# A change to a kernel

A Trainium2 kernel in raw Bass. Each change is traced through the code before it is run; then its result is given, and at the end why.

## The inputs

From the reference program:

~~~python
D_MODEL = 1024
BATCH = 1
SEQ = 512
DEPTH = 2
EPS = 1e-6
MLA_HEADS = 4
MLA_NOPE = 128
MLA_ROPE = 64
MLA_V = 128
MLA_Q_RANK = 384
MLA_KV_RANK = 256
MLA_ROPE_BASE = 10000.0
Q_BLOCK = 128
GLA_HEADS = 4
GLA_DK = 32
GLA_DV = 64
GLA_GATE_RANK = 16
GLA_GATE_NORM = 16.0
GLA_CHUNK = 64
RET_HEADS = 4
RET_DK = 32
RET_DV = 64
RET_CHUNK = 64
RET_ROPE_BASE = 10000.0
D_MIX = MLA_HEADS * MLA_V + GLA_HEADS * GLA_DV + RET_HEADS * RET_DV
IN_SIZES = (MLA_Q_RANK, MLA_KV_RANK, MLA_ROPE,
            GLA_HEADS * GLA_DK, GLA_HEADS * GLA_DK, GLA_HEADS * GLA_DV, GLA_GATE_RANK, GLA_HEADS * GLA_DV,
            RET_HEADS * RET_DK, RET_HEADS * RET_DK, RET_HEADS * RET_DV, RET_HEADS * RET_DV)
D_IN = sum(IN_SIZES)
D_FF = 2816
CONV_W = 3
DEPTH_2 = 1
HEAD_DIM = 64
BRANCH_WIDTH = D_MODEL // 2
A_GROUPS = ((128, 1), (512, 4), (2048, 16))
A_HEADS = BRANCH_WIDTH // HEAD_DIM
B_HEADS = BRANCH_WIDTH // HEAD_DIM
B_KV_HEADS = B_HEADS // 4
M_HEADS = 4
N_MEM = 256
def setup_inputs(seed=0):
    out = dict(first_inputs(seed))
    for name, value in second_inputs(seed + 1).items():
        if name != "x":
            out[name + "_2"] = value
    return out
def setup_inputs(seed=0):
    import zlib
    import numpy as np
    out = dict(_drawn_inputs(seed))
    spreads = {}
    factors = {'mla_q_norm': 3.836,
     'gla_b_gate': 8.0,
     'gla_out_norm': 7.28,
     'ret_out_norm': 7.267,
     'ffn_norm': 2.8,
     'ffn_conv_b': 3.773,
     'q_norm_2': 8.0,
     'k_norm_2': 8.0,
     'g_mem_2': 4.842}
    for name, (base, spread) in spreads.items():
        noise = np.random.default_rng([zlib.crc32(name.encode()), seed]).standard_normal(out[name].shape)
        drawn = base * np.exp(spread * noise) if base else spread * noise
        out[name] = __import__('jax').numpy.asarray(drawn.astype(out[name].dtype))
    for name, factor in factors.items():
        out[name] = (out[name] * factor).astype(out[name].dtype)
    return out
~~~

## The kernel

This version passes the check below. Parts that the changes do not touch are left out, as marked.

~~~python
import math
from collections import defaultdict
from contextlib import ExitStack
from functools import partial
import numpy as np
import concourse.bass as bass
from concourse import mybir
F32 = mybir.dt.float32
F32R = mybir.dt.float32r
BF16 = mybir.dt.bfloat16
U8 = mybir.dt.uint8
ALU = mybir.AluOpType
ACT = mybir.ActivationFunctionType
AX = mybir.AxisListType
P = 128
S = 512
NT = S // P
D = 1024
# ... lines 19 to 29 left out
RES = 4
# ... lines 31 to 33 left out
M_HEADS, N_MEM = 4, 256
# ... lines 35 to 102 left out
def build(nc, A, out, PER):
    ctx = ExitStack()
    sems = {}
    def sem(name):
        if name not in sems:
            sems[name] = ctx.enter_context(nc.semaphore(name))
        return sems[name]
    with ctx:
# ... lines 111 to 137 left out
        def at(name, kib, shape, dt=F32):
            n = int(np.prod(shape[1:])) * (4 if dt in (F32, F32R) else 2)
            assert (kib + H_KIB) * 1024 + n <= room, (name, kib, n, room)
            return nc.alloc_sbuf_tensor_at(name, shape, dt, offset=ARENA + int((kib + H_KIB) * 1024))
        h_hi, h_lo = at("h_hi", -32, [P, KD, S], F32R), at("h_lo", -16, [P, KD, S], F32R)
# ... lines 143 to 177 left out
        x_in = at("x_in", 52, [P, NT, D])
# ... lines 179 to 193 left out
        win_in = at("win_in", 72, [P, RES, 768])
        win = at("win", 40, [P, RES, 768], BF16)
        sgates = [at("sgate_a", 40, [P, 4, S]), at("sgate_b", 56, [P, 4, S])]
        sgates.append(sgates[1])
        y_br = at("y_br", 64, [P, 2, S])
# ... lines 199 to 205 stand in the diff
        km = at("km", 32, [P, M_HEADS, N_MEM])
        vm = at("vm", 36, [P, 2, S])
        mem_t = at("mem_t", 64, [P, KD, N_MEM])
        g_row = at("g_row", 32, [P, D])
        o_br = at("o_br", 72, [P, NT, S])
        rms_x = at("rms_x", 86, [P, S])
        prob2, prob2_t = at("prob2", 80, [P, 2, 768]), at("prob2_t", 86, [P, 2, 768])
        prob_m, prob_mt = at("prob_m", 88, [P, 2, N_MEM]), at("prob_mt", 90, [P, 2, N_MEM])
        out_sb = at("out_sb", 72, [P, RES, D])
        y_tok = at("y_tok", -16, [P, RES, D])
# ... lines 216 to 224 left out
        ps = ctx.enter_context(nc.psum_tensor("ps", [P, 8, 512], F32))
# ... lines 226 to 229 left out
        def upto(eng, name, k=None):
            k = count[name] if k is None else k
            return layer[eng] * PER.get(name, 0) + CREDIT.get(name, 0) + k
        def tick(name, by=1):
            count[name] += by
            return by
# ... lines 236 to 239 left out
        def wsrc(name, l, c0, n, k0=0, k=None):
# ... lines 241 to 263 left out
        def two(name, c0, n=256, k0=0, k=None):
# ... lines 265 to 294 left out
        C2_GA = C2_BQ + 3
# ... lines 296 to 315 left out
        def mla_groups():
            groups = []
            for no, t in enumerate(MLA_ORDER):
                insts = []
                for h in range(HEADS):
                    L, lo = (t + 1) * P, 64 * (h % 2)
                    q0 = t * P
                    score = [(0, L, qn[:, h, q0:q0 + P], kn[:, h, 0:L], True, False),
# ... lines 324 to 326 left out
                    insts.append(Inst(L, score, (q0, causal) if no < 2 else None, [v_mla[:, k, h * P:h * P + P] for k in range(t + 1)],
# ... lines 328 to 330 left out
        class Pair:
            def __init__(self, score, mask, pv):
                self.score, self.mask, self.pv = score, mask, pv
                self.width = len(pv[0]) * P
        def a_pairs():
            pairs = []
            for hp in range(A_HEADS // 2):
                buf = qk[:, hp % 2]
                for r in range(RES):
                    own = slice(r * P, r * P + P)
                    score = [(0, S, lambda lo, b=buf, o=own: (b[lo:lo + 64, 0, o], b[lo:lo + 64, 1, :]))]
                    for gi in (1, 2):
                        score.append((S + (gi - 1) * P, P,
                                      lambda lo, b=buf, o=own, g=gi: (b[lo:lo + 64, 2 * g, o], b[lo:lo + 64, 2 * g + 1, o])))
                    pv = []
                    for e in range(2):
                        vcol = lambda gi: slice((gi * A_HEADS + 2 * hp + e) * HD, (gi * A_HEADS + 2 * hp + e + 1) * HD)
                        pv.append([av[:, c, vcol(0)] for c in range(RES)] + [av[:, r, vcol(1)], av[:, r, vcol(2)]])
                    pairs.append(Pair(score, win[:, r, :], pv))
            return pairs
        def b_pairs():
            pairs = []
# ... lines 353 to 359 stand in the diff
        A_BANKS = lambda p, e: 4 + 2 * e
        B_BANKS = lambda p, e: 4 + 2 * (p % 2) + e
        def m_groups():
            groups = []
            for r in range(RES):
                insts = []
                for h in range(M_HEADS):
                    score = [(0, N_MEM, q_m[:, h, r * P:r * P + P], km[:, h, :], True, True)]
                    insts.append(Inst(N_MEM, score, None, [vm[:, c, h * P:h * P + P] for c in range(2)], h * P, P))
# ... lines 369 to 378 left out
        def wide_ps(bank, n):
            if n <= S:
                return ps[:, bank, 0:n]
            return ps[:, bank:bank + 2, :].rearrange("p b n -> p (b n)")[:, 0:n]
        def att_pe(pe, groups, probs, probs_t, fill={}, lead=None, ready=None, paired=False):
# ... lines 384 to 388 left out
            def scores(i):
                for c0, n, lhs, rhs, a, b in insts[i].score:
                    ins = pe.matmul(score_ps(banks, i, c0, n), lhs, rhs, start=a, stop=b)
                ins.then_inc(sem("score"), tick("score"))
            def first_part(i):
                c0, n, lhs, rhs, a, b = insts[i].score[0]
                pe.matmul(score_ps(banks, i, c0, n), lhs, rhs, start=a, stop=b)
            def second_parts(i):
                for j in (i, i + 1):
                    c0, n, lhs, rhs, a, b = insts[j].score[1]
                    ins = pe.matmul(score_ps(banks, j, c0, n), lhs, rhs, start=a, stop=b and len(insts[j].score) == 2)
                    if len(insts[j].score) == 2:
                        ins.then_inc(sem("score"), tick("score"))
                for j in (i, i + 1):
                    if len(insts[j].score) == 3:
                        c0, n, lhs, rhs, a, b = insts[j].score[2]
                        pe.matmul(score_ps(banks, j, c0, n), lhs, rhs, start=a, stop=b).then_inc(sem("score"), tick("score"))
# ... lines 406 to 452 left out
        def att_act(act, groups, pr, pt, fill={}, lead=None):
# ... lines 454 to 456 left out
            def copy(i):
                n = len(insts[i].pv) * P
                act.wait_ge(sem("pt_done"), upto(act, "pt_done", base + i + 1))
                act.activation(pt[:, i % 2, 0:n], wide_ps(T_BANK, n), ACT.Copy).then_inc(sem("pt_copied"), tick("pt_copied"))
# ... lines 461 to 477 left out
        def att_dve(dve, groups, fill={}, early={}):
# ... lines 479 to 493 left out
            for i, it in enumerate(insts):
                dve.wait_ge(sem("score"), upto(dve, "score", base + i + 1))
# ... lines 496 to 507 left out
                if i - 2 in fill:
                    fill[i - 2]()
                if i % size == 1 and i > 1:
                    norm(i // size - 1)
            norm(len(groups) - 1)
            for i in (len(insts) - 2, len(insts) - 1):
                if i in fill:
# ... lines 515 to 534 stand in the diff
                pe.wait_ge(sem("p_exp"), upto(pe, "p_exp", i + 1))
                if i:
                    pe.wait_ge(sem("pt_copied"), upto(pe, "pt_copied", i))
                if e == 0 and p and p % RES == 0:
                    pe.wait_ge(sem("norm_kept"), upto(pe, "norm_kept", hbase + p // RES))
                for k in range(len(pairs[p].pv[e])):
                    c = k * P
                    ins = pe.transpose(ps[:, T_BANK + c // 512, c % 512:c % 512 + P], probs[:, e, c:c + P], ident)
                ins.then_inc(sem("pt_done"), tick("pt_done"))
            def values(p):
# ... lines 545 to 548 left out
                n = len(pairs[p].pv[0])
                for k in range(n):
                    for e in range(2):
                        ins = pe.matmul(ps[64 * e:64 * e + 64, O_BANK, r * P:r * P + P], pairs[p].pv[e][k],
                                        probs_t[:, e, k * P:k * P + P], start=(k == 0), stop=(k == n - 1))
                ins.then_inc(sem("pair_pv"), tick("pair_pv"))
            def factor(h):
                pe.wait_ge(sem("pair_inv"), upto(pe, "pair_inv", hbase + h + 1))
                for r in range(RES):
                    ins = pe.transpose(ps[:, T_BANK, r * P:r * P + P], inv[:, r * P:r * P + P], ident)
# ... lines 559 to 580 left out
        def pair_act(act, pairs, bank, pr, pt, norm, fill={}, lead=None, between=False):
# ... lines 582 to 589 left out
            def copy(p, e):
                n = pairs[p].width
                act.wait_ge(sem("pt_done"), upto(act, "pt_done", base + 2 * p + e + 1))
                act.activation(pt[:, e, 0:n], wide_ps(T_BANK, n), ACT.Copy).then_inc(sem("pt_copied"), tick("pt_copied"))
                act.wait_ge(sem("pt_copied"), upto(act, "pt_copied"))
            def keep_norm(h):
# ... lines 596 to 598 left out
                act.activation(norm[:], ps[:, T_BANK, :], ACT.Copy).then_inc(sem("norm_kept"), tick("norm_kept"))
# ... lines 600 to 624 left out
        def pair_dve(dve, pairs, bank, inv, norm, fill={}):
            base, hbase = att_base["dve"], att_base["dve_pair"]
            def reduce(p, e):
# ... lines 628 to 630 left out
                dve.wait_ge(sem("score"), upto(dve, "score", i + 1))
                if pairs[p].mask is not None:
                    dve.tensor_tensor(part, part, pairs[p].mask, ALU.add).then_inc(sem("masked"), tick("masked"))
# ... lines 634 to 676 left out
        def norm_stat(pe, sums, tile, bank):
            pe.wait_ge(sem("sq_joined"), upto(pe, "sq_joined", sums))
            pe.matmul(ps[:, bank, 0:tile.shape[-1]], ones[:, :], tile, start=True, stop=True).then_inc(sem("stat"), tick("stat"))
# ... lines 680 to 682 left out
        def norm_factor(act, first, bank, dim, dst, bias=eps):
            act.wait_ge(sem("stat"), upto(act, "stat", first + 1))
            n = dst.shape[-1]
            act.activation(dst, ps[:, bank, 0:n], ACT.Ln, bias=bias[:, 0:1], scale=1.0 / dim).then_inc(sem("log_ms"), tick("log_ms"))
# ... lines 687 to 694 left out
        def parts_act(act, first, hi, fulls, start=0, raw=False, after={}):
            for k, t in enumerate(hi, start):
                act.wait_ge(sem("h_full"), upto(act, "h_full", first + k + 1))
# ... lines 698 to 703 left out
        def parts_dve(dve, first, full, hi, lo, fulls, after={}):
# ... lines 705 to 707 left out
                dve.tensor_tensor(lo[k], fulls[k % 2], hi[k].bitcast(F32), ALU.subtract).then_inc(sem("h_lo"), tick("h_lo"))
                dve.wait_ge(sem("h_lo"), upto(dve, "h_lo"))
# ... lines 710 to 716 left out
        def normed(dve, tiles, gain, factor, stat_no):
            def full(k, dst):
                if k == 0:
                    dve.wait_ge(sem("rms"), upto(dve, "rms", stat_no + 1))
                dve.scalar_tensor_tensor(dst, tiles[k], gain[:, k:k + 1], factor, ALU.mult, ALU.mult).then_inc(sem("h_full"), tick("h_full"))
                dve.wait_ge(sem("h_full"), upto(dve, "h_full"))
            return full
        def product(pe, dst, lhs, rhs, order, first=True, last=True, ready=None):
            for j, k in enumerate(order):
                (lh, ll), (rh, rl) = lhs(k), rhs(k)
                if ready is not None:
                    pe.wait_ge(sem("h_lo"), upto(pe, "h_lo", ready + j + 1))
# ... lines 729 to 732 left out
        def features(pe, slot, half, K, hi, lo, bank, cols=P, n=S, k0=0, first=True, last=True, ready=None, order=None):
# ... lines 734 to 737 left out
        def two_tiles(pe, slot, K, hi, lo, banks, widths, ready, order=None, before={}, turn=None):
            wh, wl = slot_view(w_hi, slot, K), slot_view(w_lo, slot, K)
            order = order or range(K)
            for j, k in enumerate(order):
                for i in before.get(j, ()):
                    turn(i)
                pe.wait_ge(sem("h_lo"), upto(pe, "h_lo", ready + j + 1))
                for half in range(2):
                    c, dst = slice(half * P, half * P + widths[half]), ps[0:widths[half], banks[half], :]
                    last = j == len(order) - 1
# ... lines 748 to 766 left out
        def tokens(pe, slot, half, K, hi, lo, bank, tiles=(0, 1), c0=0, n=256, ready=None):
            wh, wl = slot_view(w_hi, slot, K), slot_view(w_lo, slot, K)
            for j, t in enumerate(tiles):
                ins = product(pe, ps[:, bank, j * n:j * n + n],
                              lambda k: (hi[:, k, t * P:t * P + P], lo[:, k, t * P:t * P + P]),
                              lambda k: (wh[:, k, c0:c0 + n], wl[:, k, c0:c0 + n]), range(K),
                              ready=ready if j == 0 else None)
            return ins
        SLOT_A = [(0, 0, 1, 2, 2, 3, 4, 4, 5, 6, 6, 7), range(8, 20), range(20, 32),
# ... lines 776 to 787 left out
        FILL_M = {k: k for k in range(16)}
# ... lines 789 to 800 left out
        PART = {"q": 0, "kv": 3, "y": 5, "ffn": 13}
# ... lines 802 to 812 left out
        def _(sp):
# ... lines 814 to 822 left out
            def rotated_keys():
# ... lines 824 to 827 left out
                sp.wait_ge(sem("h_lo"), upto(sp, "h_lo", PART["q"] + 3))
# ... lines 829 to 866 left out
            def swap_halves(hp, j, t):
                n = 6 * hp + j
                sp.wait_ge(sem("tile_copied"), upto(sp, "tile_copied", t + 1))
                if n > 3:
                    sp.wait_ge(sem("roped"), upto(sp, "roped", n - 3))
                for b in range(4):
                    sp.dma_start(swapped[32 * b:32 * b + 32, (n + 2) % 4], qk[32 * (b ^ 1):32 * (b ^ 1) + 32, hp % 2, j]).then_inc(
                        sem(f"swapped{n % 4}"), 16)
            for c, (K, parts) in enumerate(second):
                if c == C2_MA:
                    sp.wait_ge(sem("pair_pv"), upto(sp, "pair_pv", PAIRS))
                    sp.dma_start(late[:], A["c_late"]).then_inc(sem("late_loaded"), 16)
                if c == C2_GB:
                    sp.wait_ge(sem("h_lo"), upto(sp, "h_lo", 12))
                    sp.dma_start(mem_in[:], A["mem_2"][0].rearrange("(t p) d -> p t d", p=P)).then_inc(sem("mem_loaded"), 16)
                if c == C2_MM + 1:
                    sp.wait_ge(sem("o_norm"), upto(sp, "o_norm", RES))
                    sp.dma_start(g_row[:], A["g_post_2"].to_broadcast([P, D])).then_inc(sem("g_row_loaded"), 16)
                load(c, c % 2, parts, K)
                if c == C2_V + 1:
                    sp.wait_ge(sem("stat"), upto(sp, "stat", 2))
                    sp.dma_start(a_cos[:], A["c_arope"][:, 0]).then_inc(sem("rope_loaded"), 16)
# ... lines 889 to 891 left out
                for hp in range(4):
                    first = C2_QK + 3 * hp if hp else 0
                    for i in range(3):
                        if c == first + 2 + i + (i if hp == 0 else 0):
                            for j in (2 * i, 2 * i + 1):
                                swap_halves(hp, j, 2 * first + j)
            for r in range(RES):
                dst = out[0].rearrange("(n r) d -> r n d", r=RES)[r]
                for half in range(2):
                    cols = slice(half * 512, half * 512 + 512)
# ... lines 902 to 907 left out
        def _(pool):
# ... lines 909 to 924 left out
                                       A[name][0].rearrange("(p k) -> p k", k=1)).then_inc(sem("init_g"), 16)
            for l in range(DEPTH):
                layer[pool] = l
                pool.wait_ge(sem("tile_copied"), upto(pool, "tile_copied", 2 * C_UQ + 1))
                for j in range(2):
# ... lines 930 to 935 stand in the diff
                pe.wait_ge(sem("w_split"), upto(pe, "w_split", c + 1))
            def bank_free(t):
                if not isinstance(t, int) or t > 3:
                    pe.wait_ge(sem("tile_copied"), upto(pe, "tile_copied", t - 3))
            def tile(t, K, hi, lo, kind="f", width=P, **kw):
# ... lines 941 to 944 left out
                if kind == "f":
                    ins = features(pe, c % 2, half, K, hi, lo, t % 4, width, **kw)
                else:
                    ins = tokens(pe, c % 2, half, K, hi, lo, t % 4, (2 * half, 2 * half + 1))
# ... lines 949 to 962 left out
            with pe.Fori(0, DEPTH) as l:
                layer[pe] = l
                att_base.update(pe=0, pe_o=0)
                def pairs(q, k, banks, heads=range(4)):
# ... lines 967 to 1005 left out
                for t in range(2 * CH_Z):
# ... lines 1007 to 1015 left out
                    elif t == 2:
# ... lines 1017 to 1019 left out
                        features(pe, 1, 0, KD, h_hi, h_lo, 2, first=False, order=range(5, KD)).then_inc(sem("tile_done"), tick("tile_done"))
# ... lines 1021 to 1042 left out
                pe.wait_ge(sem("h_lo"), upto(pe, "h_lo", PART["q"] + 3))
                for t in range(2 * C_UQ, 2 * C_UKV):
                    tile(t, 3, cq_hi[:, 0:3], cq_lo[:, 0:3])
                pe.wait_ge(sem("h_lo"), upto(pe, "h_lo", PART["kv"] + 2))
# ... lines 1047 to 1058 left out
                pe.wait_ge(sem("roped"), upto(pe, "roped", 3))
                def ret_pairs(first):
                    if not first:
                        pe.wait_ge(sem("roped"), upto(pe, "roped", 5))
# ... lines 1063 to 1072 left out
                def turn_y(j):
# ... lines 1074 to 1077 left out
                    if j in (1, 2):
                        pe.wait_ge(sem("h_lo"), upto(pe, "h_lo", PART["y"] + j))
# ... lines 1080 to 1097 left out
                def out_linear(m, *js):
                    split_ready(C_OUT)
                    pe.wait_ge(sem("o_copied"), upto(pe, "o_copied", 4))
                    for j in js:
                        pe.wait_ge(sem("h_lo"), upto(pe, "h_lo", PART["y"] + (j + 1 if m == 0 else 4)))
                        out_part(m, j)
                att_pe(pe, mla_groups(), prob, prob_t, paired=True, fill={
# ... lines 1105 to 1107 left out
                    lead=last_values, ready=values_kept)
# ... lines 1109 to 1117 left out
                for first in (0, 2):
                    for j in range(4, KD):
                        if first == 0:
                            pe.wait_ge(sem("h_lo"), upto(pe, "h_lo", PART["y"] + j + 1))
# ... lines 1122 to 1133 left out
                def up_tile(i, s, half):
# ... lines 1135 to 1138 left out
                    features(pe, s, half, KD, h_hi, h_lo, 2 * s + half,
                             ready=PART["ffn"] if s + half == 0 else None).then_inc(sem("tile_done"), 1)
# ... lines 1141 to 1151 left out
                with pe.Fori(0, 2) as i:
                    for q in range(2):
                        for part, K in enumerate(DOWN_K):
# ... lines 1155 to 1157 left out
                            for half in range(2):
                                if part == 0:
                                    pe.wait_ge(sem("tile_copied"), upto(pe, "tile_copied", T_DOWN + 4 * i + 2 * q + half - 3))
                                features(pe, j % 2, half, K, hid_hi, hid_lo, 2 * q + half, k0=8 * part,
                                             first=part == 0, last=part == 2).then_inc(sem("tile_done"), tick("tile_done"))
# ... lines 1163 to 1199 left out
            def merge_tile(c0, k, first, part=None):
                if k % 4 == 2:
                    pe.wait_ge(sem("h_lo"), upto(pe, "h_lo", first + 4))
# ... lines 1203 to 1218 left out
            pair_pe(pe, a_pairs(), A_BANKS, 1, prob2, prob2_t, inv_a,
                    fill=slots(*[(SLOT_A[hp][2 * j + part], partial(next_tile, hp, j, part))
                                 for hp in range(4) for j in range(6) for part in range(2)]),
                    lead=partial(tile2, 2 * C2_V + 11, "t"), ready=values_copied, roped={RES * hp: 6 * hp + 6 for hp in range(4)})
# ... lines 1223 to 1229 left out
            tile2(2 * C2_GA + 1)
            def turn_b(j):
                pe.wait_ge(sem("h_norm"), upto(pe, "h_norm", j + 1))
                if j == 4:
                    pe.wait_ge(sem("roped"), upto(pe, "roped", 25))
                pe.matmul(ps[:, 4 + j % 4, :], swap32, q_b[:, j, :], start=True, stop=True).then_inc(sem("rot"), tick("rot"))
# ... lines 1236 to 1241 left out
            tile2(2 * C2_GA + 2)
            turn_b(4)
            tile2(2 * C2_GA + 3)
            pe.wait_ge(sem("roped"), upto(pe, "roped", 29))
            for j in range(2):
                ins = pe.matmul(ps[:, 6 + j, :], late[:, j * P:j * P + P], q_b[:, 4, :], start=True, stop=True)
            ins.then_inc(sem("k_spread"), tick("k_spread"))
            merge_tile(C2_MA, 0, 8)
            pe.wait_ge(sem("k_b"), upto(pe, "k_b", 2))
# ... lines 1251 to 1256 stand in the diff
            for k in range(KD):
                if k > 3:
                    pe.wait_ge(sem("mem_t"), upto(pe, "mem_t", k - 3))
                for t in range(2):
                    ins = pe.transpose(ps[:, 4 + k % 4, t * P:t * P + P], mem_in[:, t, k * P:k * P + P], ident)
# ... lines 1262 to 1269 left out
            pe.wait_ge(sem("h_lo"), upto(pe, "h_lo", 20))
            for j in range(3):
                chunk2(C2_KV + j, "f" if j < 2 else "m", hi=mem_hi, lo=mem_lo, n=N_MEM)
            def last_memory():
                chunk2(C2_KV + 3, "m", hi=mem_hi, lo=mem_lo, n=N_MEM)
# ... lines 1275 to 1277 left out
            pe.wait_ge(sem("h_lo"), upto(pe, "h_lo", 24))
            att_pe(pe, m_groups(), prob_m, prob_mt, lead=last_memory, ready=memory_kept,
                   fill={i: partial(merge_tile, C2_MB, k, 20) for i, k in FILL_M.items()})
# ... lines 1281 to 1284 left out
            def turn_x(j):
                if j == 0:
                    pe.wait_ge(sem("x_normed"), upto(pe, "x_normed", KD))
                    pe.wait_ge(sem("h_lo"), upto(pe, "h_lo", 28))
# ... lines 1289 to 1299 left out
            def out_piece(p):
# ... lines 1301 to 1306 left out
                own = slice(r * P, r * P + P)
# ... lines 1308 to 1312 left out
            for k in range(KD):
                pe.wait_ge(sem("h_lo"), upto(pe, "h_lo", 28 + k + 1))
                for r in range(RES):
                    dst, own = ps[:, piece_bank(r), 0:256], slice(r * P, r * P + P)
# ... lines 1317 to 1326 left out
        def _(act):
# ... lines 1328 to 1334 left out
            def high(c, slot, K, loaded):
                n = K * 256
                act.wait_ge(sem(f"w_loaded{slot}"), upto(act, f"w_loaded{slot}", 16 * loaded))
                act.activation(w_hi[:, slot, 0:n], w_raw[:, slot, 0:n], ACT.Copy).then_inc(sem("w_high"), 1)
            act.dma_start(norm_in[0:8], A["attn_norm"].rearrange("l (k p) -> k l p", p=P)).then_inc(sem("init_norm"), 16)
            act.preload_act_table_set("natural_log_exp_and_others")
            for l in range(DEPTH):
                act.wait_ge(sem("gains_turned"), l + 1)
                act.activation(gains[:, l, 0:8], ps[:, l, 0:8], ACT.Copy).then_inc(sem("init_gains"), 1)
            def high_start(slot):
                act.wait_ge(sem(f"w_loaded{slot}"), 32)
                act.activation(w_hi[:, slot], w_raw[:, slot], ACT.Copy).then_inc(sem("w_high"), 1)
            for k in range(KD):
# ... lines 1348 to 1350 left out
                act.activation(x_t[:, k], ps[:, MAIN + k % 4, :], ACT.Copy).then_inc(sem("init_xt"), 1)
# ... lines 1352 to 1368 left out
            with act.Fori(0, DEPTH) as l:
# ... lines 1370 to 1375 left out
                act.activation(gains[:, :, 8:G_N], ps[:, 5, 0:DEPTH * P].rearrange("p (l n) -> p l n", l=DEPTH)[:, :, 8:G_N],
                               ACT.Copy).then_inc(sem("gains_kept"), tick("gains_kept"))
# ... lines 1378 to 1382 left out
                def lin_turned(no, dst, bank):
                    act.wait_ge(sem("kd_turned"), upto(act, "kd_turned", no + 1))
                    act.activation(dst[:], ps[:, bank, :].rearrange("p (t n) -> p t n", t=NT), ACT.Copy).then_inc(sem("kd_t"), tick("kd_t"))
                    act.wait_ge(sem("kd_t"), upto(act, "kd_t"))
                def lin_copy(no, dst, banks, halves=(0, 1)):
                    for b in halves:
                        act.wait_ge(sem("o_lin"), upto(act, "o_lin", 2 * no + b + 1))
                        act.activation(dst[:, 2 * b:2 * b + 2], ps[:, banks[b], :].rearrange("p (t n) -> p t n", t=2),
                                       ACT.Copy).then_inc(sem("o_copied"), tick("o_copied"))
# ... lines 1392 to 1416 left out
                act.activation(stats[:, 120:124], ps[:, 7, 0:NT], ACT.Copy).then_inc(sem("tok_kept"), tick("tok_kept"))
# ... lines 1418 to 1434 left out
                for t in range(3, 2 * CH_Z):
# ... lines 1436 to 1452 left out
                    if t == 15:
                        act.activation(spare[:, 4:5], eps[:], ACT.Copy).then_inc(sem("held_act"), tick("held_act"))
# ... lines 1455 to 1457 left out
                        act.activation(spare[:, 4:5], eps[:], ACT.Copy).then_inc(sem("held_act"), tick("held_act"))
# ... lines 1459 to 1481 left out
                def high_y(j):
                    k = Y_ORDER[j]
                    act.wait_ge(sem("y_turned"), upto(act, "y_turned", j + 1))
                    act.activation(y_hi[:, k], ps[:, Y_BANKS[j], :], ACT.Copy, scale=col(G_OUT + k, 1)).then_inc(sem("h_hi"), tick("h_hi"))
# ... lines 1486 to 1494 left out
                att_act(act, mla_groups(), prob, prob_t, fill={
# ... lines 1496 to 1499 left out
                    lead=last_values)
# ... lines 1501 to 1503 left out
                for m in range(KD):
# ... lines 1505 to 1509 left out
                    act.activation(h_hi[:, m], x_t[:, m], ACT.Copy, scale=col(G_FFN + m, 1)).then_inc(sem("h_hi"), tick("h_hi"))
                    act.wait_ge(sem("h_hi"), upto(act, "h_hi"))
                norm_factor(act, 3, STAT_BANK, D, rms_f[:])
                act.activation(spare[:, 4:5], eps[:], ACT.Copy).then_inc(sem("held_act"), tick("held_act"))
                act.preload_act_table_set("silu_and_others")
                with act.Fori(0, KF // 2) as i:
                    for s in range(2):
# ... lines 1517 to 1529 left out
                        act.activation(hid_hi[:, bass.ds(f, 1), :].rearrange("p a n -> p (a n)"), b_sb[:], ACT.Copy).then_inc(sem("hid_hi"), 1)
# ... lines 1531 to 1560 left out
            def high2(c):
                if c < len(second):
# ... lines 1563 to 1565 left out
                    for q in range(2):
                        act.activation(w_hi[:, slot, q * n:q * n + n], w_raw[:, slot, q * n:q * n + n],
                                       ACT.Copy).then_inc(sem("w_high"), 1)
# ... lines 1569 to 1576 left out
            def branch_parts(first):
                parts_act(act, first, [gt_hi[:, k] for k in range(4)], fulls2)
# ... lines 1579 to 1597 left out
            pair_act(act, a_pairs(), A_BANKS, prob2, prob2_t, norm_a, between=True, lead=partial(copy_values, 11),
                     fill=slots(*[(SLOT_A[hp][2 * j + 1], partial(copy_qk, hp + 1, j) if hp < 3 else partial(copy_b, j))
                                  for hp in range(4) for j in range(6)]))
            act.wait_ge(sem("pair_pv"), upto(act, "pair_pv", PAIRS))
            norm_sq(act, tiles_of(q_b), tiles_of(sq_b))
# ... lines 1603 to 1607 left out
            for k in range(2):
                copy2(2 * C2_GA + k, sgates[0][:, k], func=ACT.Silu)
            act.wait_ge(sem("v_turned"), 1)
            act.activation(v_b[:], ps[:, T_BANK, :].rearrange("p (t n) -> p t n", t=NT), ACT.Copy).then_inc(sem("v_kept"), 1)
            act.wait_ge(sem("v_kept"), 1)
            parts_act(act, 8, [gt_hi[:, k] for k in (0, 1)], fulls2)
            copy2(2 * C2_GA + 2, sgates[0][:, 2], func=ACT.Silu)
# ... lines 1615 to 1624 stand in the diff
            for k in range(2):
                copy2(2 * C2_GB + k, sgates[1][:, k], False, func=ACT.Silu)
            for k in range(KD):
                act.wait_ge(sem("mem_turned"), upto(act, "mem_turned", k + 1))
                if k == 0:
                    act.wait_ge(sem("merged"), upto(act, "merged", 8))
                act.activation(mem_t[:, k], ps[:, 4 + k % 4, 0:N_MEM], ACT.Copy).then_inc(sem("mem_t"), tick("mem_t"))
# ... lines 1632 to 1638 left out
            norm_factor(act, 7, STAT_BANK, D, rms_a[:, 0:N_MEM])
# ... lines 1640 to 1642 left out
            branch_parts(20)
# ... lines 1644 to 1658 left out
            def merged_high(k):
                act.wait_ge(sem("merged"), upto(act, "merged", 16 + k + 1))
                act.activation(h2_hi[:, k], merged[:, k], ACT.Copy).then_inc(sem("h_hi"), tick("h_hi"))
                act.wait_ge(sem("h_hi"), upto(act, "h_hi"))
            for k in range(16):
                merge_copy(2, C2_MM, k)
                if 4 <= k < 12:
                    j = k - 4
                    act.wait_ge(sem("x_turned"), upto(act, "x_turned", j + 1))
                    act.activation(out_sb[:, j // 2, j % 2 * 512:j % 2 * 512 + 512], ps[:, 4 + j % 4, :],
                                   ACT.Copy).then_inc(sem("x_kept"), tick("x_kept"))
# ... lines 1670 to 1675 left out
            def token_factor(r):
                act.wait_ge(sem("sq_bias"), upto(act, "sq_bias", r + 1))
                act.activation(sq_col[r], sq_part(3, r), ACT.Ln, bias=sq_col[r], scale=1.0 / D).then_inc(sem("log_ms"), tick("log_ms"))
# ... lines 1679 to 1690 left out
        def _(dve):
# ... lines 1692 to 1701 left out
            def split_low(c, slot, K):
# ... lines 1703 to 1705 left out
                dve.tensor_tensor(w_lo[:, slot, 0:n], w_raw[:, slot, 0:n], w_hi[:, slot, 0:n].bitcast(F32),
                                  ALU.subtract).then_inc(sem("w_split"), 1)
            layer[dve] = 0
            dve.wait_ge(sem("init_gains"), DEPTH)
            for k in range(KD):
# ... lines 1711 to 1717 left out
                dve.scalar_tensor_tensor(h_lo[:, k], src, gain, h_hi[:, k].bitcast(F32), ALU.mult,
                                         ALU.subtract).then_inc(sem("raw_lo"), 1)
# ... lines 1720 to 1739 left out
            def rope(z, rot, cos, sin, dst, t):
# ... lines 1741 to 1744 left out
                dve.tensor_tensor(dst, dst, t, ALU.add).then_inc(sem("roped"), tick("roped"))
                dve.wait_ge(sem("roped"), upto(dve, "roped"))
            with dve.Fori(0, DEPTH) as l:
# ... lines 1748 to 1751 left out
                hi, lo = [h_hi[:, k] for k in range(KD)], [h_lo[:, k] for k in range(KD)]
# ... lines 1753 to 1756 left out
                def evict(t, dst, scale=None):
# ... lines 1758 to 1760 left out
                    rows = dst.shape[0]
# ... lines 1762 to 1939 left out
                                             ALU.subtract).then_inc(sem("h_lo"), tick("h_lo"))
                    dve.wait_ge(sem("h_lo"), upto(dve, "h_lo"))
# ... lines 1942 to 1963 left out
                                             ALU.subtract).then_inc(sem("h_lo"), tick("h_lo"))
                    dve.wait_ge(sem("h_lo"), upto(dve, "h_lo"))
# ... lines 1966 to 1986 left out
                with dve.Fori(0, KF // 2) as i:
                    for s in range(2):
# ... lines 1989 to 2010 left out
                        dve.tensor_tensor(hid_lo[:, bass.ds(f, 1), :].rearrange("p a n -> p (a n)"), b_sb[:],
                                                       hid_hi[:, bass.ds(f, 1), :].rearrange("p a n -> p (a n)").bitcast(F32),
                                                       ALU.subtract).then_inc(sem("hid_lo"), 1)
# ... lines 2014 to 2018 left out
                with dve.Fori(0, 2) as i:
                    for q in range(2):
                        for part in range(2):
                            split_low(C_DOWN + 6 * i + 3 * q + part + 2, (3 * q + part) % 2, DOWN_K[(part + 2) % 3])
                        for half in range(2):
# ... lines 2024 to 2036 left out
                            dve.scalar_tensor_tensor(one(h_lo), one(x_t), g[:, bass.ds(G_NEXT + m, 1)], one(h_hi).bitcast(F32),
                                                     ALU.mult, ALU.subtract).then_inc(sem("raw_lo"), 1)
# ... lines 2039 to 2056 left out
            def classed(k, dst):
                if k == 0:
                    dve.wait_ge(sem("rms"), upto(dve, "rms", 1))
                dve.scalar_tensor_tensor(by_row(dst), by_class(x_t[:, k]), col(G_NEXT + k, 1), by_class(rms_x[:]), ALU.mult,
                                         ALU.mult).then_inc(sem("h_full"), tick("h_full"))
                dve.wait_ge(sem("h_full"), upto(dve, "h_full"))
# ... lines 2063 to 2073 left out
            parts_dve(dve, 0, classed, [h2_hi[:, k] for k in range(KD)], [h2_lo[:, k] for k in range(KD)], fulls3,
                      after={1: partial(split2, 2), 4: scaled_and_split})
# ... lines 2076 to 2082 left out
            def branch_parts(b, c0, first, after={}):
                def gated(k, dst):
                    dve.wait_ge(sem("tile_copied"), upto(dve, "tile_copied", 2 * c0 + k + 1))
                    if b < 2:
                        src = o_br[:, k, :]
                    else:
                        dve.wait_ge(sem("o_turned"), upto(dve, "o_turned", k + 1))
                        src = ps[:, 4 + k, :]
                    dve.tensor_tensor(dst, src, sgates[b][:, k], ALU.mult).then_inc(sem("h_full"), tick("h_full"))
                    dve.wait_ge(sem("h_full"), upto(dve, "h_full"))
                parts_dve(dve, first, gated, [gt_hi[:, k] for k in range(4)], [gt_lo[:, k] for k in range(4)], fulls2,
                          after=after)
# ... lines 2095 to 2108 left out
            def rope_qk(hp, j):
                z, n = qk[:, hp % 2, j], 6 * hp + j
                dve.wait_ge(sem("tile_copied"), upto(dve, "tile_copied", 2 * (C2_QK + 3 * hp if hp else 0) + j + 1))
# ... lines 2112 to 2116 left out
                dve.tensor_tensor(z, z, tmp2[:], ALU.add).then_inc(sem("roped"), tick("roped"))
                dve.wait_ge(sem("roped"), upto(dve, "roped"))
# ... lines 2119 to 2127 left out
            pair_dve(dve, a_pairs(), A_BANKS, inv_a, norm_a,
                     fill=slots((0, partial(split2, C2_QK + 4)),
                                *[(SLOT_A[hp][2 * j + 1] + 2, partial(rope_qk, hp + 1, j)) for hp in range(3) for j in range(6)],
                                *[(SLOT_A[hp][2 * j + 1] + 1, partial(split2, C2_QK + 3 * hp + 3 + j // 2 + 2))
                                  for hp in range(4) for j in (1, 3, 5)]))
            dve.wait_ge(sem("late_loaded"), 16)
            ax_cos, ax_sin = late[:, 3 * P:3 * P + S], late[:, 3 * P + S:3 * P + 2 * S]
            def norm_b(j):
                dve.wait_ge(sem("rms"), upto(dve, "rms", 2 + j + 1))
                z = q_b[:, j]
# ... lines 2138 to 2140 left out
            def rope_b(j):
                dve.wait_ge(sem("rot"), upto(dve, "rot", j + 1))
                rope(q_b[:, j], ps[:, 4 + j % 4, :], ax_cos, ax_sin, q_b[:, j], tmp2[:])
            for j in range(5):
                norm_b(j)
            def ropes():
                for j in range(4):
                    rope_b(j)
# ... lines 2149 to 2164 stand in the diff
            for n in (4, 2, 1):
                dve.tensor_tensor(mem_sq[:, 0:n], mem_sq[:, 0:n], mem_sq[:, n:2 * n], ALU.add).then_inc(
                    sem("sq_joined"), tick("sq_joined"))
                dve.wait_ge(sem("sq_joined"), upto(dve, "sq_joined"))
            split2(C2_MQ + 1)
# ... lines 2170 to 2172 left out
            branch_parts(1, C2_GB, 20)
# ... lines 2174 to 2180 left out
            att_dve(dve, m_groups(), fill={i: partial(merge_m, k) if k else partial(split2, C2_MB + 1) for i, k in FILL_M.items()})
            split2(C2_MM)
            branch_parts(2, C2_GM, 24, after={1: partial(split2, C2_GM + 3)})
            def merged_low(k):
                dve.wait_ge(sem("h_hi"), upto(dve, "h_hi", 28 + k + 1))
                dve.tensor_tensor(h2_lo[:, k], merged[:, k], h2_hi[:, k].bitcast(F32), ALU.subtract).then_inc(sem("h_lo"), tick("h_lo"))
                dve.wait_ge(sem("h_lo"), upto(dve, "h_lo"))
# ... lines 2188 to 2207 left out
            def token_bias(r):
                dve.tensor_reduce(sq_col[r], stats[:, 128 + 4 * r:131 + 4 * r], AX.X, ALU.add).then_inc(sem("sq_sum"), tick("sq_sum"))
                dve.wait_ge(sem("sq_sum"), upto(dve, "sq_sum"))
                dve.tensor_scalar(sq_col[r], sq_col[r], 1.0 / D, EPS, ALU.mult, ALU.add).then_inc(sem("sq_bias"), tick("sq_bias"))
# ... lines 2212 to 2270 left out
~~~

## The check

Each version is built for the chip and then run in the instruction-level simulator with its race detector on. The run must end, and the outputs must be finite and agree with the reference within bounds. A version can fail by a data race, a semaphore race, a deadlock, NaN or inf, wrong values, a read of memory that it has not written, or a refusal by the build. The simulator fills memory that was never written with NaN and refuses most reads of bytes that still belong to an earlier tile.

## Change 1, to the kernel above

~~~diff
--- before.py
+++ after.py
@@ -199,7 +199,9 @@
         gate_br = at("gate_br", 68, [P, 2, S])
         qk = at("qk", 48, [P, 2, 6, S])
         q_b = at("q_b", 48, [P, 5, S])
-        k_b = at("k_b", 60, [P, 2, S])
+        q_lo = at("q_lo", 48, [P, 5, S], F32R)
+        q_stack = [at("q_stack0", 32, [P, 4, S], F32R), at("q_stack1", 40, [P, 4, S], F32R)]
+        k_hi, k_lo = at("k_hi", 60, [P, 2, S], F32R), [at("k_lo0", 56, [P, S], F32R), at("k_lo1", 92, [P, S], F32R)]
         v_b = at("v_b", 58, [P, NT, P])
         q_m = at("q_m", 48, [P, 4, S])
         mem_in = at("mem_in", 40, [P, 2, D])
@@ -353,7 +355,9 @@
             for hp in range(B_HEADS // 2):
                 j = hp // 2
                 for r in range(RES):
-                    score = [(0, S, lambda lo, hp=hp, j=j, r=r: (q_b[lo:lo + 64, hp, r * P:r * P + P], k_b[lo:lo + 64, j, :]))]
+                    own = slice(r * P, r * P + P)
+                    score = [(0, S, lambda lo, hp=hp, j=j, o=own: (q_stack[lo // 64][:, hp, o], k_hi[:, j, :])),
+                             (0, S, lambda lo, hp=hp, j=j, o=own: (q_stack[lo // 64][lo:lo + 64, hp, o], k_lo[j][lo:lo + 64, :]))]
                     pairs.append(Pair(score, None, [[v_b[:, c, j * HD:j * HD + HD] for c in range(RES)]] * 2))
             return pairs
         PAIRS = 16
@@ -515,20 +519,24 @@
                     fill[i]()
             att_base["dve"] += len(insts)
             att_base["dve_pv"] += len(insts)
-        def pair_pe(pe, pairs, bank, ring, probs, probs_t, inv, fill={}, lead=None, ready=None, roped={}):
+        def pair_pe(pe, pairs, bank, ring, probs, probs_t, inv, fill={}, lead=None, ready=None, roped={}, stacked={}):
             base, pbase, hbase = att_base["pe"], att_base["pe_pair"], att_base["pe_pair"] // RES
             def scores(p):
                 if p in roped:
                     pe.wait_ge(sem("roped"), upto(pe, "roped", roped[p]))
+                if p in stacked:
+                    pe.wait_ge(sem("q_stacked"), stacked[p])
                 if p >= ring:
                     pe.wait_ge(sem("p_exp"), upto(pe, "p_exp", base + 2 * (p - ring) + 2))
                 parts = pairs[p].score
-                for c0, n, ops in parts:
+                for m, (c0, n, ops) in enumerate(parts):
+                    first = m == 0 or parts[m - 1][0] != c0
+                    last = m + 1 == len(parts) or parts[m + 1][0] != c0
                     for e in range(2):
                         lhs, rhs = ops(64 * e)
                         b, c = bank(p, e) + c0 // 512, c0 % 512
-                        ins = pe.matmul(ps[:, b, c:c + n], lhs, rhs, start=True, stop=True)
-                        if c0 == parts[-1][0]:
+                        ins = pe.matmul(ps[:, b, c:c + n], lhs, rhs, start=first, stop=last)
+                        if m + 1 == len(parts):
                             ins.then_inc(sem("score"), tick("score"))
             def turn(p, e):
                 i = base + 2 * p + e
@@ -930,6 +938,12 @@
                     for b in range(8):
                         pool.dma_start(rot_l[16 * b:16 * b + 16, j], lin[16 * (b ^ 1):16 * (b ^ 1) + 16, 2 + j]).then_inc(
                             sem(f"l_rotated{j}"), 16)
+            for t in range(4):
+                pool.wait_ge(sem("q_low"), 2 * t + 2)
+                if t:
+                    pool.wait_ge(sem("q_stacked"), 32 * t)
+                pool.dma_start(q_stack[0][64:128, t], q_lo[0:64, t]).then_inc(sem("q_stacked"), 16)
+                pool.dma_start(q_stack[1][0:64, t], q_lo[64:128, t]).then_inc(sem("q_stacked"), 16)
         @block.tensor
         def _(pe):
             def split_ready(c):
@@ -1251,6 +1265,7 @@
             def values_kept():
                 pe.wait_ge(sem("v_kept"), 1)
             pair_pe(pe, b_pairs(), B_BANKS, 2, prob_b, prob_bt, inv_b, lead=partial(merge_tile, C2_MA, 1, 8), ready=values_kept,
+                    stacked={RES * t: 32 * t + 32 for t in range(4)},
                     fill=slots(*[(i, partial(merge_tile, C2_MA, k, 8, part)) for i, (k, part) in SLOT_B.items()]))
             chunk2(C2_GB)
             pe.wait_ge(sem("mem_loaded"), 16)
@@ -1615,10 +1630,19 @@
             parts_act(act, 8, [gt_hi[:, 2]], fulls2, 2)
             copy2(2 * C2_GA + 3, sgates[0][:, 3], func=ACT.Silu)
             act.preload_act_table_set("exp_and_others")
+            def query_high(t):
+                act.wait_ge(sem("h_full"), upto(act, "h_full", 8 + t + 1))
+                act.activation(q_stack[0][0:64, t], q_b[0:64, t], ACT.Copy).then_inc(sem("q_high"), 1)
+                act.activation(q_stack[1][64:128, t], q_b[64:128, t], ACT.Copy).then_inc(sem("q_high"), 1)
+            act.wait_ge(sem("k_spread"), upto(act, "k_spread", 1))
+            query_high(0)
+            for j in range(2):
+                act.activation(k_hi[:, j], ps[:, 6 + j, :], ACT.Copy).then_inc(sem("q_high"), 1)
             parts_act(act, 8, [gt_hi[:, 3]], fulls2, 3)
             merge_copy(0, C2_MA, 0)
             pair_act(act, b_pairs(), B_BANKS, prob_b, prob_bt, norm_bt, lead=partial(merge_copy, 0, C2_MA, 1),
                      fill=slots(*[(i, partial(merge_copy, 0, C2_MA, k, k == 15)) for i, (k, part) in SLOT_B.items() if part != 0],
+                                *[(3 * t - 3, partial(query_high, t)) for t in range(1, 4)],
                                 *[(i // 3 * 3 + 3, partial(high2, C2_MA + k // 2 + 2)) for i, k in odd_b()]))
             act.preload_act_table_set("silu_and_others")
             act.wait_ge(sem("pair_out"), upto(act, "pair_out", 2 * RES))
@@ -2149,16 +2173,24 @@
             def last_rope():
                 split2(C2_MA)
                 rope_b(4)
-            def keys_spread():
-                dve.wait_ge(sem("k_spread"), upto(dve, "k_spread", 1))
+            def query_low(t):
+                for e in range(2):
+                    rows = slice(64 * e, 64 * e + 64)
+                    dve.wait_ge(sem("q_high"), 2 * t + e + 1 + (2 if t else 0))
+                    dve.tensor_tensor(q_lo[rows, t], q_b[rows, t], q_stack[e][rows, t].bitcast(F32), ALU.subtract).then_inc(
+                        sem("q_low"), 1)
+            def keys_low():
+                query_low(0)
                 for j in range(2):
-                    dve.tensor_copy(k_b[:, j], ps[:, 6 + j, :]).then_inc(sem("k_b"), tick("k_b"))
-                    dve.wait_ge(sem("k_b"), upto(dve, "k_b"))
-            branch_parts(0, C2_GA, 8, after={0: ropes, 1: last_rope, 2: keys_spread})
+                    dve.wait_ge(sem("q_high"), j + 3)
+                    dve.tensor_tensor(k_lo[j][:], ps[:, 6 + j, :], k_hi[:, j].bitcast(F32), ALU.subtract).then_inc(
+                        sem("k_b"), tick("k_b"))
+            branch_parts(0, C2_GA, 8, after={0: ropes, 1: last_rope, 2: keys_low})
             split2(C2_MA + 1)
             pair_dve(dve, b_pairs(), B_BANKS, inv_b, norm_bt,
                      fill=slots((0, partial(split2, C2_MA + 2)), *[(i, partial(merge, 0, C2_MA, k)) for i, (k, part) in SLOT_B.items() if k % 4 > 1 and part != 0],
                                 *[(i // 3 * 3 + 4, partial(split2, C2_MA + k // 2 + 2)) for i, k in odd_b()],
+                                *[(3 * t + 1, partial(query_low, t)) for t in range(1, 4)],
                                 (3 * PAIRS - 2, partial(split2, C2_MA + 9))))
             split2(C2_MQ)
             dve.wait_ge(sem("sq"), upto(dve, "sq", 13))
~~~

### Trace

1. The hunks, in order.
- Allocation: `k_b` goes. `q_lo` is added at 48 (10 KiB), `q_stack0` at 32 and `q_stack1` at 40 (8 KiB each), `k_hi` at 60 (4 KiB), `k_lo0` at 56 and `k_lo1` at 92 (2 KiB each).
- `b_pairs`: each score becomes two accumulating parts.
- `pair_pe`: a `stacked` wait, and `start`/`stop` by equal `c0`.
- Pool: eight DMAs from `q_lo` into the missing halves of the stacks, semaphore `q_stacked`.
- PE call: `stacked={0:32, 4:64, 8:96, 12:128}`.
- ACT: `query_high`, and `k_hi` copies from banks 6 and 7, semaphore `q_high`.
- DVE: `query_low` and `keys_low`, semaphores `q_low` and `k_b`.

2. Score arithmetic. Part 0 multiplies 128 rows of `q_stack[e]` by `k_hi[:, j, :]`; part 1 multiplies 64 rows of the high query by `k_lo[j]`. `q_stack[0]` has high at rows 0:64 and low at 64:128; `q_stack[1]` has the reverse. This needs both halves of `k_hi[:, j]` to hold the same key; the old code read `k_b[lo:lo + 64, j, :]` for either half, which agrees with that. The sum is hi·hi + lo·hi + hi·lo, a correct split product.

3. PSUM flags. For B pairs both parts have c0 = 0: m=0 gives first=True, last=False, and m=1 gives first=False, last=True. The e loop alternates banks `4 + 2 * (p % 2) + e`, so the two open groups sit in different banks and neither `first_mm` clears the other's bits, which the Trainium skill's PSUM page gives as the condition. For A pairs c0 is 0, 512, 640, all distinct, so every matmul keeps start and stop True. The `score` increment falls on the last part, twice per pair, as before.

4. `q_high` counts. ACT order: query 0 gives 1, 2; keys give 3, 4; queries 1, 2, 3 give 5..6, 7..8, 9..10. DVE waits for `2 * t + e + 1 + (2 if t else 0)`: t=0 gives 1, 2; t=1 gives 5, 6; t=3 gives 9, 10. Keys wait `j + 3` = 3, 4. All match.

5. `q_low` and `q_stacked`. DVE adds two per t; Pool waits 2t+2 = 2, 4, 6, 8. Two DMAs per t add 32, and Pool waits 32t before the next pair of DMAs. PE waits at multiples of 32 are therefore met only when both have landed in full, as the DMA page requires.

6. Is the query roped before `query_high(0)` reads it? `h_full` at 9 comes before `ropes`, which is in `after={0: ropes`. The ACT wait on `k_spread` just above covers it: PE issues that increment after `roped` reaches 29. Queries 1 to 3 follow on the same ACT queue.

7. In-place writes. `q_lo` lies exactly on `q_b`, and each subtraction writes the element it reads. ACT has finished with that half when `q_high` is met. `k_lo0` at 56..58 lies on `q_b[:, 4]`, whose last printed reader is the `k_spread` matmul; `k_lo` is written after `q_high` 3, behind that increment. No harm there. The other tenants of 92..94 and the earlier ones of 32..40 are partly in left-out lines.

8. Deadlock. `query_high(1)` is in ACT slot 0 and `query_low(1)` in DVE slot 4, ahead of pair 4. `query_low(3)` is in DVE slot 10, far ahead of pair 12. Query 0 needs only `h_full` 9 and `k_spread`, both produced before `keys_low`. No cycle appears.

9. `q_stack1` at 40..48 against `sgates[0]`, `sgate_a` at 40..48. Tile t of the gate is read by `gated(t)`, which increments `h_full` to 8+t+1. `query_high(t)` waits for exactly `8 + t + 1`, and the Pool DMA comes behind `q_high` through `q_low`. This overlay is ordered.

10. Who else has 40..48? `mem_in = at("mem_in", 40, [P, 2, D])` is 2·1024·4 = 8 KiB, the whole of `q_stack1`. SP writes it: `if c == C2_GB:` then `sp.wait_ge(sem("h_lo"), upto(sp, "h_lo", 12))` then `sp.dma_start(mem_in[:], ...)`. The 12th `h_lo` is the end of branch A's four gated parts, which was when `sgate_a` fell free. It occurs in `branch_parts(0, C2_GA, 8, ...)`, before `pair_dve(dve, b_pairs(), ...)` begins. So that wait says nothing of the B pairs' scores.

11. Could SP reach `C2_GB` only after the last B scores, through the weight loads before it? Merge A takes 16 tiles at two per chunk, so `C2_MA` to `C2_MA + 7`. DVE's fills split `C2_MA + k // 2 + 2` up to 8, then `C2_MA + 9` in slot 46; the PE then runs `chunk2(C2_GB)`. That places `C2_GB` at `C2_MA + 8`. The loads before the memory DMA end with `C2_MA + 7`, which must have been issued before DVE splits it, the fill at k = 11.

That split stands in the middle of `pair_dve`. Later reduces follow it on the same queue, and scores of later pairs wait on `p_exp` from those reduces. SP is thus past its last earlier load while pairs remain. The body of `load` is left out, but any wait in it for chunk 7 has to clear before that fill.

12. Accesses in collision. After `h_lo` 12 the DMA of 1 MiB over all 128 partitions goes into 40..48. The PE reads `q_stack[1][:, hp, o]` for e = 1 of every pair, with hp 3 serving pairs 12 to 15. No printed semaphore goes from those matmuls to SP before the DMA. Before the change this region was idle then, since the queries were read at 48..58; the new tenant outlives the old release. The diff leaves the SP block alone.

13. Remaining region: `km` at 32 and `vm` at 36 lie over `q_stack0`. Their values come from `chunk2(C2_KV + j, ...)`, PE work issued after `pair_pe`, so a copy that waits on it comes after the score reads. `y_br` at 64 starts where `k_hi` ends.

14. Weighing. The split, its counts and the flags hold. The memory load over `q_stack1` during B scores is unordered on every schedule, so the race detector should meet it first. Left to run on a chip, it could also replace queries by memory rows and give wrong values. The forecast is a data race between the `mem_in` DMA and the PE reads of `q_stack1`.

Verdict before the run: it fails with a data race (chance of passing: 6 in 100).

### Result

The version failed with a data race.

~~~text
RaceCondition: Single-core race (core 0)
WRITE(mem_in_131) without proper synchronization with prior op WRITE(q_stack1_125) that updates q_stacked to 96, but this WRITE only waited on q_stacked >= 64. Both are SDMA packets (numbered per (queue, engine) ring, over the whole run, in the order their producers registered them): prior is packets on SWDGE queue 0 (qPoolDynamic) engines 0,1,2,3,4,5,6,7,8,9,10,11,12,13,14,15 (#51 on engine 0); current is packets on HWDGE queue of SP (qSPDynamicHW) engines 0,1,2,3,4,5,6,7,8,9,10,11,12,13,14,15 (#378 on engine 0): different DMA queues, and nothing but a waited semaphore orders packets across q [cut]
Prior Instruction I-957 :  PL DMACopy out=[dt.float32r@q_stack1_125_set+1024:[[2048, 64], [1, 512]]] in=[dt.float32r@q_lo_123_set+164864:[[2560, 64], [1, 512]]] queue=qPoolDynamic mode=Copy oob_is_err=True cce_op=AluOpType.bypass single_packet=False ant_dge_precooked=False  update:S[q_stacked]+=16
Current Instruction I-812 :  SP DMACopy wait:S[h_lo]>=54 out=[dt.float32@mem_in_131_set:[[2048, 128], [1024, 2], [1, 1024]]] in=[dt.float32@in_mem_2_dram_set:[[1024, 128], [131072, 2], [1, 1024]]] queue=qSPDynamicHW mode=Copy oob_is_err=True cce_op=AluOpType.bypass single_packet=False ant_dge_precooked=True  update:S[mem_loaded]+=16
~~~

## Trying a fix

Steps 10 to 12 found it. The reported partner is Pool's t=2 DMA (offset +1024, `q_stacked` 96), not a PE read; `mem_in_131` waits only `h_lo` 54 and has 64 behind it. A release after all B pairs is needed, but placed behind the loads those pairs need. The message is cut.

~~~diff
--- before.py
+++ after.py
@@ -885,6 +885,7 @@
                     sp.wait_ge(sem("pair_pv"), upto(sp, "pair_pv", PAIRS))
                     sp.dma_start(late[:], A["c_late"]).then_inc(sem("late_loaded"), 16)
-                if c == C2_GB:
+                if c == C2_GB + 2:
                     sp.wait_ge(sem("h_lo"), upto(sp, "h_lo", 12))
+                    sp.wait_ge(sem("pair_pv"), upto(sp, "pair_pv", 2 * PAIRS))
                     sp.dma_start(mem_in[:], A["mem_2"][0].rearrange("(t p) d -> p t d", p=P)).then_inc(sem("mem_loaded"), 16)
                 if c == C2_MM + 1:
~~~

`pair_pv` reaches 2 * PAIRS after every B score, and those scores wait for `q_stacked` up to 128, so both stack accesses precede the memory load. Waiting before chunk C2_GB would starve the splits inside the B pairs; two chunks later their loads, up to C2_MA + 9, are already issued. The risks are a left-out early use of the next chunk, and a hidden tenant of 32..40 or 92..94. Chance of passing: 77 in 100.

The patched version passed the check.

The run confirms that a release by `pair_pv` 32 orders the load after every access to `q_stack1`; it was not run on a chip. The patch cures the race and keeps the split product. "A release after all B pairs is needed" is too strong: the last B score, `score` at 4 * PAIRS, would do. "already issued" rests on the left-out body of `load` and on the inferred place of `C2_GB` at `C2_MA + 8`. Given up is the load's overlap with the B pairs' end.

## Why change 1 failed

A load may enter reused bytes only when it is ordered after every read and write of the tenant before it, DMA writes included. The Trainium skill's DMA page gives the part on DMA writes: different queues are not ordered, and a waited completion semaphore orders their transfers. Before the change the gates were the last tenant of 40..48, so the end of branch A's gated parts was a full release.

A chip can be harmed: memory rows may replace queries that pairs still read.

The trace in hindsight. Steps 10 to 12 decided it. Step 14 predicted a race with "the PE reads of `q_stack1`"; the reported partner is a Pool DMA write, from the same missing order. Step 12 said the queries "were read at 48..58"; `hp` runs 0 to 3, so they were at 48..56, tile 4 holding the keys. Step 11 rested on left-out `load` and `odd_b`, and placed `C2_GB` by inference; the pass of the patched version, whose load stands two chunks later, agrees with that placement but does not prove it. The counts in steps 4 and 5 recompute correctly. Step 7's doubt about 92..94 and the earlier tenants of 32..40 met no report in the patched version, which left those addresses alone. The wrong values that step 14 added were never seen, since the failing run stopped at the race.

To carry over. When a change puts a longer-lived buffer under an address that a later write reuses, recheck what orders that write against both the last read and the last write of the new buffer, DMA writes included.
